# A change to a kernel

A Trainium2 kernel in Tile for eight cores. Each change is traced through the code before it is run; then its result is given, and at the end why.

## The inputs

From the reference program:

~~~python
D_MODEL = 1024
BATCH = 1
SEQ = 128
DEPTH = 2
DEC_BATCH = 1
DEC_SEQ = 512
PAST_LEN = 128
GRID_W = 64
MIX_W = D_MODEL
N_HEADS = 4
QK_DIM = 64
V_DIM = 2 * QK_DIM
ATTN_W = N_HEADS * V_DIM
F_GROUPS = 4
F_CH = (MIX_W - ATTN_W) // F_GROUPS
FOURIER_W = F_GROUPS * F_CH
QK_W = N_HEADS * 2 * QK_DIM
IN_W = 2 * QK_W + ATTN_W + FOURIER_W
ROPE_THETA = 10000.0
Q_BLOCK = 128
D_FF = 2816
N_EXPERTS = 8
TOP_K = 2
D_FF_E = 1024
N_DENSE = (DEPTH + 1) // 2
N_MOE = DEPTH // 2
N_MOD = 6
EPS = 1e-6
kernel_name = "hybrid_diffattn_fnet_prefix_dit_step"
_drawn_inputs = setup_float32
def setup_float32(seed: int = 0) -> dict:
    key = jax.random.key(0)
    ks = jax.random.split(key, 24)
    D = D_MODEL
    def nrm(k, shape, s):
        return jax.random.normal(k, shape, jnp.float32) * s
    return {
        "x_prompt": nrm(ks[0], (BATCH, SEQ, D), 1.0),
        "x_sample": nrm(ks[1], (DEC_BATCH, DEC_SEQ, D), 1.0),
        "cache_k": nrm(ks[2], (DEC_BATCH, DEPTH, PAST_LEN, N_HEADS, 2, QK_DIM), 1.0),
        "cache_v": nrm(ks[3], (DEC_BATCH, DEPTH, PAST_LEN, N_HEADS, V_DIM), 1.0),
        "c": nrm(ks[4], (DEC_BATCH, D), 1.0),
        "c_ctx": nrm(ks[5], (D,), 1.0),
        "g_attn_pre": 1.0 + nrm(ks[6], (DEPTH, D), 0.05),
        "g_attn_post": 1.0 + nrm(ks[7], (DEPTH, D), 0.05),
        "g_ffn_pre": 1.0 + nrm(ks[8], (DEPTH, D), 0.05),
        "g_ffn_post": 1.0 + nrm(ks[9], (DEPTH, D), 0.05),
        "w_ada": nrm(ks[10], (DEPTH, D, N_MOD * D), 0.5 * D ** -0.5),
        "b_ada": nrm(ks[11], (DEPTH, N_MOD * D), 0.01),
        "w_in": nrm(ks[12], (DEPTH, D, IN_W), D ** -0.5),
        "lam_params": nrm(ks[13], (DEPTH, 4, QK_DIM), 0.1),
        "g_subln": 1.0 + nrm(ks[14], (DEPTH, V_DIM), 0.05),
        "w_fnet": nrm(ks[15], (DEPTH, F_GROUPS, F_CH, F_CH), F_CH ** -0.5),
        "w_out": nrm(ks[16], (DEPTH, MIX_W, D), MIX_W ** -0.5),
        "w_gate": nrm(ks[17], (N_DENSE, D, D_FF), D ** -0.5),
        "w_up": nrm(ks[18], (N_DENSE, D, D_FF), D ** -0.5),
        "w_down": nrm(ks[19], (N_DENSE, D_FF, D), D_FF ** -0.5),
        "w_router": nrm(ks[20], (N_MOE, D, N_EXPERTS), D ** -0.5),
        "e_gate": nrm(ks[21], (N_MOE, N_EXPERTS, D, D_FF_E), D ** -0.5),
        "e_up": nrm(ks[22], (N_MOE, N_EXPERTS, D, D_FF_E), D ** -0.5),
        "e_down": nrm(ks[23], (N_MOE, N_EXPERTS, D_FF_E, D), D_FF_E ** -0.5),
    }
def setup_float32(seed=0):
    import zlib
    import numpy as np
    out = dict(_drawn_inputs(seed))
    spreads = {}
    factors = {}
    for name, (base, spread) in spreads.items():
        noise = np.random.default_rng([zlib.crc32(name.encode()), seed]).standard_normal(out[name].shape)
        drawn = base * np.exp(spread * noise) if base else spread * noise
        out[name] = __import__('jax').numpy.asarray(drawn.astype(out[name].dtype))
    for name, factor in factors.items():
        out[name] = (out[name] * factor).astype(out[name].dtype)
    return out
def setup_inputs():
    return {k: jnp.asarray(v).astype(jnp.bfloat16) for k, v in setup_float32(0).items()}
~~~

## The kernel

This version passes the check below. Parts that the changes do not touch are left out, as marked.

~~~python
import math
import numpy as np
import ml_dtypes
import concourse.tile as tile
import concourse.bass as bass
from concourse import mybir
from concourse.libnrt import CoreAddress, logical_to_physical_core_id
from concourse.replica_groups import get_dma_mask_from_physical
from concourse.kernels.custom_comms.mesh import tile_mesh_allgather_device, tile_mesh_alltoall_device
BF = mybir.dt.bfloat16
F32 = mybir.dt.float32
U32 = mybir.dt.uint32
I32 = mybir.dt.int32
AF = mybir.ActivationFunctionType
OP = mybir.AluOpType
AX = mybir.AxisListType
G8 = [list(range(8))]
EPS = 1e-6
CAP = 256
def input_shard_spec():
    ax = ("core_a", "core_b", "hbm")
    return {
        "w_gate": (None, None, ax),
        "w_up": (None, None, ax),
        "w_down": (None, ax, None),
        "e_gate": (None, ax, None, None),
        "e_up": (None, ax, None, None),
        "e_down": (None, ax, None, None),
    }
def _tables():
# ... lines 31 to 39 left out
    cols = np.tile(np.arange(64), 8)
    inv = 1.0 / (10000.0 ** (np.arange(0, 32, 2, dtype=np.float32) / 32))
    def tab(pos):
        ang = pos.astype(np.float32)[:, None] * inv[None, :]
        return np.concatenate([ang, ang], axis=-1)
# ... lines 45 to 48 left out
    R = np.zeros((128, 128))
    for b in range(4):
        for i in range(16):
            R[b * 32 + i, b * 32 + 16 + i] = -1
            R[b * 32 + 16 + i, b * 32 + i] = 1
    ident = np.eye(128)
    cst = np.concatenate([ident, R.T, np.full((128, 128), 1 / 1024), np.full((128, 128), 1 / 128)], 1)
    pc = np.zeros((8, 128, 2), np.float32)
    pc[1::2, :, 0] = 1.0
# ... lines 58 to 62 left out
    mt[:, 256:] = np.arange(CAP)
    f = lambda a: np.ascontiguousarray(a).astype(bf)
    return dict(ft=f(ft), fp=f(fp), fc=f(fc), cs=f(np.stack([cos, sin])), cst=f(cst), pc=pc, mt=f(mt),
                iota=np.tile(np.arange(8, dtype=np.float32), (128, 1)))
def kernel(tc, ins, outs):
    nc = tc.nc
    T = {k: nc.inline_tensor(v, name="tb_" + k) for k, v in _tables().items()}
    pid = nc.sync.partition_id()
    par = pid % 2
    hd = pid // 2
    with tc.sbuf_pool(name="w", bufs=1) as W, tc.sbuf_pool(name="s", bufs=1) as S, \
            tc.sbuf_pool(name="s2", bufs=2) as S2, tc.psum_pool(name="ps", bufs=1) as PS:
        nps = [0]
        def psb(dt=F32, i=None):
            if i is None:
                i = nps[0] % 4
                nps[0] += 1
            return PS.tile([128, 1024 if dt == F32 else 2048], dt, name=f"psb{i}", tag=f"psb{i}")
        dma = nc.sync.dma_start
        def gate(d, *after):
            for i in after:
                tc.add_manual_dep(d.ins, i.ins.name, mybir.DependencyInfo(mybir.DependencyClass.Sync, mybir.DependencyReason.DATA), reason="dma window")
        gates = []
        def gdma(**kw):
            d = nc.sync.dma_start(**kw)
            gate(d, *gates)
            return d
        tab = dict(load=None, users=[])
        def dep(a, b, cls):
            tc.add_manual_dep(a.ins, b.ins.name, mybir.DependencyInfo(cls, mybir.DependencyReason.DATA), reason="act table")
        def after(b, a):
            dep(b, a, mybir.DependencyClass.NoSync)
            return b
        def last_pool():
            return next(i for i in reversed(nc.cur_bb.bb.instructions) if i.engine == mybir.EngineType.Pool)
        def act_table(name):
            t = nc.scalar.preload_act_table_set(name)
            for u in tab["users"]:
                dep(t, u, mybir.DependencyClass.NoSync)
            tab["load"], tab["users"] = t, []
        def act(*a, **kw):
            i = nc.scalar.activation(*a, **kw)
            dep(i, tab["load"], mybir.DependencyClass.NoSync)
            tab["users"].append(i)
            return i
        adma = nc.scalar.dma_start
        crow = W.tile([16, 128], BF, name="crow")
        dma(out=crow[0:8, :], in_=ins["c_ctx"].rearrange("(k p) -> k p", p=128))
        dma(out=crow[8:16, :], in_=ins["c"][0].rearrange("(k p) -> k p", p=128))
        cst = W.tile([128, 512], BF, name="cst")
        cdma = adma(out=cst[:], in_=T["cst"][:, :])
        ident, RT, ones_d, ones_v = cst[:, 0:128], cst[:, 128:256], cst[:, 256:384], cst[:, 384:512]
        wA = W.tile([128, 8, 256], BF, name="wA", tag="wA")
        dma(out=wA[:], in_=ins["w_ada"][0][:, bass.ds(pid * 256, 256)].rearrange("(k p) f -> p k f", p=128))
        rowsA = W.tile([18, 128], BF, name="rowsA")
        adma(out=rowsA[0:16, :], in_=ins["g_attn_pre"].rearrange("l (k p) -> (l k) p", p=128))
        dma(out=rowsA[16:18, :], in_=ins["b_ada"][0, bass.ds(pid * 256, 256)].rearrange("(k p) -> k p", p=128))
        xall = S.tile([128, 5, 1024], BF, name="xall", tag="hn")
        dma(out=xall[:, 0, :], in_=ins["x_prompt"][0])
        for i in range(4):
            dma(out=xall[:, 1 + i, :], in_=ins["x_sample"][0, i * 128:(i + 1) * 128, :])
        rows = W.tile([60, 128], BF, name="rows")
        for j, n in enumerate(("g_attn_post", "g_ffn_pre", "g_ffn_post")):
# ... lines 126 to 131 left out
        def load_win(l, part=(0, 1)):
            if 0 in part:
                w_in.append(W.tile([128, 8, 384], BF, name=f"win{l}", tag=f"win{l}"))
            t = w_in[l]
            src = ins["w_in"][l]
            cols = ((0, 64, pid * 64), (64, 64, pid * 64 + 512), (128, 128, hd * 128 + 1024), (256, 128, hd * 128 + 1536))
            for i, (o, n, s) in enumerate(cols):
                if i // 2 in part:
                    gdma(out=t[:, :, o:o + n], in_=src[:, bass.ds(s, n)].rearrange("(k p) f -> p k f", p=128))
        kc = W.tile([128, 2, 64], BF, name="kc")
        vc = W.tile([128, 2, 128], BF, name="vc")
        cs = W.tile([128, 2, 512], BF, name="cs")
        pc = W.tile([128, 2], F32, name="pc")
        lpt = W.tile([128, 512], BF, name="lpt", tag="lpt")
        def loads_pro():
            load_win(0, (0,))
        def loads_pro2():
            load_win(0, (1,))
            gdma(out=cs[:], in_=T["cs"].rearrange("a p t -> p a t"))
            ckv = ins["cache_k"][0].rearrange("l t h m d -> t l (h m d)")
            cvv = ins["cache_v"][0].rearrange("l t h d -> t l (h d)")
            gdma(out=kc[:], in_=ckv[:, :, bass.ds(pid * 64, 64)])
            gdma(out=vc[:], in_=cvv[:, :, bass.ds(hd * 128, 128)])
            gdma(out=pc[:], in_=T["pc"][bass.ds(pid, 1)].rearrange("a p c -> (a p) c"))
            gdma(out=lpt[:], in_=ins["lam_params"].rearrange("l a d -> (l a d)").partition_broadcast(128))
        w_out = []
        def load_wout(l):
            t = W.tile([128, 8, 1024], BF, name=f"wout{l}", tag="wout")
            for h in (1, 0):
                gdma(out=t[:, 4 * h:4 * h + 4, :], in_=ins["w_out"][l, h * 512:(h + 1) * 512, :].rearrange("(k p) d -> p k d", p=128))
            w_out.append(t)
        def loads_mixer0():
            fT = W.tile([128, 4, 512], BF, name="fT", tag="fT")
            gdma(out=fT[:], in_=T["ft"][bass.ds(par, 1)].rearrange("a (k p) t -> p (a k) t", p=128))
            fP = W.tile([128, 128], BF, name="fP")
            gdma(out=fP[:], in_=T["fp"][bass.ds(par, 1)].rearrange("a p t -> (a p) t"))
            fC = W.tile([128, 128], BF, name="fC")
            gdma(out=fC[:], in_=T["fc"][bass.ds(par, 1)].rearrange("a p t -> (a p) t"))
            wfn = W.tile([128, 2, 128], BF, name="wfn")
            for l in range(2):
                gdma(out=wfn[:, l, :], in_=ins["w_fnet"][l, bass.ds(hd, 1)].rearrange("a p e -> (a p) e"))
            xo = W.tile([80, 1024], BF, name="xo")
            gdma(out=xo[0:16, :], in_=ins["x_prompt"][0, bass.ds(pid * 16, 16), :])
            gdma(out=xo[16:80, :], in_=ins["x_sample"][0, bass.ds(pid * 64, 64), :])
            wBC = W.tile([128, 10240], BF, name="wBC", tag="slA")
            wB = wBC[:, 0:4096].rearrange("p (k f) -> p k f", k=8)
            gdma(out=wB, in_=ins["w_ada"][0][:, bass.ds(pid * 512 + 2048, 512)].rearrange("(k p) f -> p k f", p=128))
            wC = wBC[:, 4096:10240].rearrange("p (k f) -> p k f", k=8)
            load_wout(0)
            wdn = W.tile([128, 8704], BF, name="wdn", tag="slB")
            wg = wdn[:, 0:2816].rearrange("p (k f) -> p k f", k=8)
            gdma(out=wg, in_=ins["w_gate"][0].rearrange("(k p) f -> p k f", p=128))
            wu = wdn[:, 2816:5632].rearrange("p (k f) -> p k f", k=8)
            gdma(out=wu, in_=ins["w_up"][0].rearrange("(k p) f -> p k f", p=128))
            wd = wdn[:, 5632:8704].rearrange("p (k f) -> p k f", k=3)
            return fT, fP, fC, wfn, xo, wB, wC, wg, wu, wd
        def loads_owner0():
            gdma(out=wd[:, 0:2, :], in_=ins["w_down"][0, 0:256, :].rearrange("(k p) d -> p k d", p=128))
            gdma(out=wd[0:96, 2, :], in_=ins["w_down"][0, 256:352, :])
            gdma(out=wC, in_=ins["w_ada"][1][:, bass.ds(pid * 768, 768)].rearrange("(k p) f -> p k f", p=128))
        def loads_ffn0():
            load_win(1)
            wr = W.tile([128, 8, 8], BF, name="wr")
            gdma(out=wr[:], in_=ins["w_router"][0].rearrange("(k p) e -> p k e", p=128))
            sel = W.tile([128, 256 + CAP], BF, name="sel")
            gdma(out=sel[:], in_=T["mt"][:, :])
            iota = W.tile([128, 8], F32, name="iota")
            gdma(out=iota[:], in_=T["iota"][:, :])
            return wr, sel, iota
        def loads_experts(n):
            t = W.tile([128, 8, 1024], BF, name=n, tag={"e_gate": "slA", "e_down": "slB", "e_up": "slC"}[n])
            for h in range(2):
                gdma(out=t[:, 4 * h:4 * h + 4, :], in_=ins[n][0, 0, h * 512:(h + 1) * 512, :].rearrange("(k p) f -> p k f", p=128))
            return t
        epsT = W.tile([128, 1], F32, name="epsT")
        nc.vector.memset(epsT[:], EPS)
        epsT2 = W.tile([128, 1], F32, name="epsT2")
        def warm(n, after, w=512, sync=True, i=None):
            p = psb(i=i)
            for j in range(n):
                m = nc.tensor.matmul(p[:, 0:w], ident, cst[:, 0:w], start=True, stop=True)
                if j == 0:
                    dep(m, after, mybir.DependencyClass.Sync if sync else mybir.DependencyClass.NoSync)
        pcr = psb(BF)
        nc.tensor.transpose(pcr[:, 0:16], crow[:], ident[0:16, 0:16])
        cT = W.tile([128, 2, 8], F32, name="cT")
        nc.vector.tensor_copy(cT[:].rearrange("p a b -> p (a b)"), pcr[:, 0:16])
        ce = W.tile([128, 16], F32, name="ce")
        nc.vector.tensor_scalar(ce[:], cT[:].rearrange("p a b -> p (a b)"), -80.0, None, op0=OP.max)
        act(ce[:], ce[:], AF.Exp, scale=-1.0)
        nc.vector.tensor_scalar(ce[:], ce[:], 1.0, None, op0=OP.add)
        nc.vector.reciprocal(ce[:], ce[:])
        sT = W.tile([128, 4, 8], BF, name="sT")
        warm(10, cdma)
        cv = cT[:].rearrange("p a b -> p (a b)")
        nc.vector.tensor_tensor(cv, cv, ce[:], op=OP.mult)
        nc.vector.tensor_copy(sT[:, 0:2, :].rearrange("p a b -> p (a b)"), cv)
        nc.vector.tensor_tensor(sT[:, 2:4, :].rearrange("p a b -> p (a b)"), cv, sT[:, 0:2, :].rearrange("p a b -> p (a b)"), op=OP.subtract)
        ss = W.tile([128, 5], F32, name="ss")
        junk = S.tile([128, 1024], BF, name="junk", tag="hT")
        rs0 = W.tile([128, 5], F32, name="rs0")
        junk2 = S.tile([128, 1024], BF, name="junk2", tag="e1")
        hS = W.tile([128, 8, 512], BF, name="hS", tag="hS")
        hP = W.tile([128, 8, 128], BF, name="hP")
        G1 = W.tile([128, 8, 2], F32, name="G1")
        def ss_x(i):
            if i % 2 == 0:
                return act(junk[:], xall[:, i, :], AF.Square, accum_out=ss[:, i:i + 1])
            else:
                return nc.vector.scalar_tensor_tensor(junk2[:], xall[:, i, :], 1.0, xall[:, i, :], op0=OP.mult, op1=OP.mult, accum_out=ss[:, i:i + 1])
        ss_x(0)
        s1_ = ss_x(1)
        prow = psb(BF)
        nc.tensor.transpose(prow[:, 0:18], rowsA[:], ident[0:18, 0:18])
        vecA = W.tile([128, 18], F32, name="vecA")
        after(nc.vector.tensor_copy(vecA[:], prow[:, 0:18]), s1_)
        vec = W.tile([128, 60], F32, name="vec")
        def vec_rest():
            p = psb(BF)
            nc.tensor.transpose(p[:, 0:60], rows[:], ident[0:60, 0:60])
            nc.vector.tensor_copy(vec[:], p[:, 0:60])
        def gvec(j, l):
            return vecA[:, 8 * l:8 * l + 8] if j == 0 else vec[:, 16 * j + 8 * l - 16:16 * j + 8 * l - 8]
        def mod_blocks(out, w, n, bias):
            return mod_add(out, mod_mm(w, n), n, bias)
        def mod_mm(w, n):
            p = psb(i=1)
            for i in range(n):
                for k in range(8):
                    nc.tensor.matmul(p[:, 4 * i:4 * i + 4], w[:, k, i * 128:(i + 1) * 128], sT[:, :, k], start=k == 0, stop=k == 7)
            return p
        def mod_add(out, p, n, bias):
            pi = p[:, 0:4 * n].rearrange("p (i c) -> p i c", c=4)
            nc.vector.tensor_tensor(out, pi[:, :, 0:2], bias.unsqueeze(2).broadcast_to([128, n, 2]), op=OP.add)
            return nc.vector.tensor_tensor(out, out, pi[:, :, 2:4], op=OP.add)
        mA = W.tile([128, 2, 2], F32, name="mA")
        gA = mod_blocks(mA[:], wA, 2, vecA[:, 16:18])
        mAr = W.tile([128, 8, 2, 2], F32, name="mAr")
        tile_mesh_allgather_device(tc, mAr[:], mA[:], "R p i c -> S p R i c", replica_groups=G8)
        mA16 = mAr[:].rearrange("p r i c -> p (r i) c")
        loads_pro()
        warm(8, gA)
        prb = W.tile([128, 1], F32, name="prb")
        gates[:] = [nc.gpsimd.tensor_copy(prb[:], mAr[:, 7, 1, 1:2])]
        loads_pro2()
        def rs_x(sl):
            act(rs0[:, sl], ss[:, sl], AF.Ln, bias=epsT[:], scale=1.0 / 1024)
            return act(rs0[:, sl], rs0[:, sl], AF.Exp, scale=-0.5)
        def mul_x(i):
            return nc.vector.tensor_scalar(xall[:, i, :], xall[:, i, :], rs0[:, i:i + 1], None, op0=OP.mult)
        ss_x(2)
        rs_x(slice(0, 2))
        s3_ = ss_x(3)
        after(mul_x(0), s3_)
        m1_ = mul_x(1)
        r23 = rs_x(slice(2, 4))
        g1_ = nc.vector.scalar_tensor_tensor(G1[:], mA16[:, 8:16, :], 1.0, gvec(0, 0).unsqueeze(2).broadcast_to([128, 8, 2]), op0=OP.add, op1=OP.mult)
        after(g1_, m1_)
        after(ss_x(4), r23)
        rs_x(slice(4, 5))
        for i in (2, 3, 4):
            after(mul_x(i), g1_)
        def put_h(o, pw, k, c, on_act):
            if on_act:
                act(o, pw, AF.Identity, scale=G1[:, k, c:c + 1], bias=mA16[:, k, c:c + 1])
            else:
                nc.vector.tensor_scalar(o, pw, G1[:, k, c:c + 1], mA16[:, k, c:c + 1], op0=OP.mult, op1=OP.add)
        for half in range(2):
            p = psb(BF, i=half)
            for k in range(4 * half, 4 * half + 4):
                nc.tensor.transpose(p[:, (k % 4) * 128:(k % 4) * 128 + 128], xall[:, 0, k * 128:(k + 1) * 128], ident)
            for k in range(4 * half, 4 * half + 4):
                put_h(hP[:, k, :], p[:, (k % 4) * 128:(k % 4) * 128 + 128], k, 0, half == 0)
        pq0 = psb(i=0)
        def pq0_mm(k):
            nc.tensor.matmul(pq0[:, 0:512], w_in[0][:, k, 0:128], hS[:, k, :], start=k == 0, stop=k == 7)
        for tag, ks, on_act, qs in ((2, (0, 1), 0, ()), (3, (2, 3), 1, ()), (1, (4, 5), 0, (0, 1)), (2, (6,), 0, (2,)), (3, (7,), 1, (4, 3, 5, 6, 7))):
            p = psb(BF, i=tag)
            for j in range(4):
                for k in ks:
                    nc.tensor.transpose(p[:, (k % 2) * 1024 + j * 128:(k % 2) * 1024 + j * 128 + 128], xall[:, 1 + j, k * 128:(k + 1) * 128], ident)
            for k in ks:
                put_h(hS[:, k, :], p[:, (k % 2) * 1024:(k % 2) * 1024 + 512], k, 1, on_act)
            for k in qs:
                pq0_mm(k)
        vec_rest()
        fT, fP, fC, wfn, xo, wB, wC, wg, wu, wd = loads_mixer0()
        EE = [None, None]
        def expand(name, m, j, g=None, plus1=False):
            v = m[:, 8 * j:8 * j + 8, :]
            E = W.tile([128, 8, 5], F32, name=name)
            if plus1:
                pr = W.tile([128, 8, 2], F32, name=name + "p")
                nc.gpsimd.tensor_scalar(pr[:], v, 1.0, None, op0=OP.add)
                v = pr[:]
            for (a, b), c in (((0, 1), 0), ((1, 5), 1)):
                vb = v[:, :, c:c + 1].broadcast_to([128, 8, b - a])
                if g is None:
                    nc.gpsimd.tensor_copy(E[:, :, a:b], vb)
                else:
                    nc.gpsimd.tensor_tensor(E[:, :, a:b], vb, g.unsqueeze(2).broadcast_to([128, 8, b - a]), op=OP.mult)
            return E
        def q4(v):
            return v.rearrange("p d (g q) -> p d g q", q=16)
        def b4(E, d0, d1):
            return E[:, d0:d1, :].unsqueeze(3).broadcast_to([128, d1 - d0, 5, 16])
        def ada_B():
            m = W.tile([128, 4, 2], F32, name="mB4")
            mod_blocks(m[:], wB, 4, vec[:, 50:54])
            mr = W.tile([128, 8, 4, 2], F32, name="mBr")
            tile_mesh_allgather_device(tc, mr[:], m[:], "R p i c -> S p R i c", replica_groups=G8)
            mB = mr[:].rearrange("p r i c -> p (r i) c")
            EE[0] = dict(ga=expand("ga0", mB, 0, gvec(1, 0)), g2=expand("g20", mB, 2, gvec(2, 0), True),
                         s2=expand("s20", mB, 1), gf=expand("gf0", mB, 3, gvec(3, 0)))
        def ada_C(p):
            m = W.tile([128, 6, 2], F32, name="mC6")
            mod_add(m[:], p, 6, vec[:, 54:60])
            mr = W.tile([128, 8, 6, 2], F32, name="mCr")
            tile_mesh_allgather_device(tc, mr[:], m[:], "R p i c -> S p R i c", replica_groups=G8)
            mC = mr[:].rearrange("p r i c -> p (r i) c")
            EE[1] = dict(g1=expand("g11", mC, 1, gvec(0, 1), True), s1=expand("s11", mC, 0),
                         ga=expand("ga1", mC, 2, gvec(1, 1)), g2=expand("g21", mC, 4, gvec(2, 1), True),
                         s2=expand("s21", mC, 3), gf=expand("gf1", mC, 5, gvec(3, 1)))
        lsc = W.tile([128, 2], F32, name="lsc")
        def lam_calc():
            lpv = lpt[:].rearrange("p (a b d) -> p a b d", b=2, d=64)
            lpp = W.tile([128, 4, 64], F32, name="lpp")
            nc.vector.tensor_tensor(lpp[:], lpv[:, :, 0, :], lpv[:, :, 1, :], op=OP.mult)
            lps = W.tile([128, 4], F32, name="lps")
            nc.vector.tensor_reduce(lps[:], lpp[:], axis=AX.X, op=OP.add)
            act(lps[:], lps[:], AF.Exp)
            for l in range(2):
                li = 0.8 - 0.6 * math.exp(-0.3 * l)
                nc.vector.tensor_tensor(lsc[:, l:l + 1], lps[:, 2 * l + 1:2 * l + 2], lps[:, 2 * l:2 * l + 1], op=OP.subtract)
                nc.vector.tensor_scalar(lsc[:, l:l + 1], lsc[:, l:l + 1], -1.0 - li, None, op0=OP.add)
                nc.vector.tensor_scalar(lsc[:, l:l + 1], lsc[:, l:l + 1], pc[:, 0:1], 1.0, op0=OP.mult, op1=OP.add)
        KT = [W.tile([64, 640], BF, name=f"KT{l}") for l in range(2)]
        MG = [W.tile([128, 128], BF, name=f"MG{l}") for l in range(2)]
        def kt_ctx(p):
            for l in range(2):
                nc.tensor.matmul(p[0:64, 128 * l:128 * l + 128], kc[:, l, :], ident)
                nc.vector.tensor_copy(KT[l][:, 512:640], p[0:64, 128 * l:128 * l + 128])
        def mg_calc(p):
            for l in range(2):
                nc.tensor.matmul(p[:, 256 + 128 * l:384 + 128 * l], fC[:], wfn[:, l, :])
                nc.scalar.copy(MG[l][:], p[:, 256 + 128 * l:384 + 128 * l])
        def v2(t):
            return t[:].rearrange("p (c d) t -> p c (d t)", c=2)
        def pv(p):
            return p[:].rearrange("p (c f) -> p c f", c=2)[:, :, 0:320]
        last_mm = [None]
        def rstd_of(sq, name, n=8, w=80, one=None):
            p = psb()
            for k in range(n):
                last_mm[0] = nc.tensor.matmul(p[:, 0:w], one if one is not None else ones_d, sq[:, k, :], start=k == 0, stop=k == n - 1)
            rl = S2.tile([128, w], F32, name="rl" + name, tag=f"rl{w}")
            rs = S2.tile([128, w], F32, name="rs" + name, tag=f"rs{w}")
            act(rl[:], p[:, 0:w], AF.Ln, bias=epsT[:])
            act(rs[:], rl[:], AF.Exp, scale=-0.5)
            return rs
        VP = ((nc.vector, 0, 6), (nc.gpsimd, 6, 8))
        def bro(rs, n):
            return rs[:].unsqueeze(1).broadcast_to([128, n, 80])
        def post_stats(pieces, GE):
            sq = S2.tile([128, 8, 80], BF, name="sq", tag="sq")
            t = S.tile([128, 8, 80], F32, name="pt", tag="pt")
            for p, d0, d1 in pieces:
                pw = p.rearrange("p (d t) -> p d t", t=80)
                act(sq[:, d0:d1, :], pw, AF.Square)
                nc.vector.tensor_tensor(q4(t[:, d0:d1, :]), q4(pw), b4(GE, d0, d1), op=OP.mult)
            return t, rstd_of(sq, "post")
        s0x = W.tile([128, 80], F32, name="s0x")
        XG = W.tile([128, 8, 80], F32, name="XG")
        def prep_stat(i=None, on_dve=True, sq_on_dve=False):
            sq = S2.tile([128, 8, 80], BF, name="sq", tag="sq")
            if sq_on_dve:
                nc.vector.tensor_tensor(sq[:], xT[:], xT[:], op=OP.mult)
            else:
                act(sq[:], xT[:], AF.Square)
            p = psb(i=i)
            for k in range(8):
                nc.tensor.matmul(p[:, 0:80], ones_d, sq[:, k, :], start=k == 0, stop=k == 7)
            if on_dve:
                nc.vector.tensor_copy(s0x[:], p[:, 0:80])
            else:
                nc.scalar.copy(s0x[:], p[:, 0:80])
        def prep_gain(GE, parts):
            for e, d0, d1 in parts:
                e.tensor_tensor(q4(XG[:, d0:d1, :]), q4(xT[:, d0:d1, :]), b4(GE, d0, d1), op=OP.mult)
        def norm_pair(pieces, GA, GE, SE, out, nwarm, i=None, lo=None, half=None, summed=None, fill=None):
            sq = S2.tile([128, 8, 80], BF, name="sq", tag="sq")
            sw = S.tile([128, 8, 80], BF, name="sw", tag="cat")
            su = S.tile([128, 8, 80], BF, name="su", tag="zT")
            t = S.tile([128, 8, 80], F32, name="pt", tag="pt")
            B = S.tile([128, 8, 80], F32, name="nB")
            st = psb(i=i)
            st2 = psb(i=None if i is None else i + 1)
            def stat(src, o, d0, d1, first, last):
                for k in range(d0, d1):
                    last_mm[0] = nc.tensor.matmul((st2 if o else st)[:, o:o + 80], ones_d, src[:, k, :], start=first and k == 0, stop=last and k == 7)
                    if summed and o == 0 and k == 0:
                        after(last_mm[0], summed)
            q = None
            for p, d0, d1 in pieces:
                pw = p.rearrange("p (d t) -> p d t", t=80)
                nc.vector.tensor_tensor(q4(t[:, d0:d1, :]), q4(pw), b4(GA, d0, d1), op=OP.mult)
                q = act(sq[:, d0:d1, :], pw, AF.Square)
                after(act(sw[:, d0:d1, :], t[:, d0:d1, :], AF.Square), q)
                stat(sq, 0, d0, d1, True, True)
            rl = S2.tile([128, 80], F32, name="rlp", tag="rl80")
            rs = S2.tile([128, 80], F32, name="rsp", tag="rs80")
            iq = S.tile([128, 80], F32, name="iq")
            act(rl[:], st[:, 0:80], AF.Ln, bias=epsT[:])
            act(rs[:], rl[:], AF.Exp, scale=-0.5)
            act(iq[:], rl[:], AF.Exp, scale=-1.0)
            for e, d0, d1 in VP:
                e.tensor_tensor(su[:, d0:d1, :], xT[:, d0:d1, :], t[:, d0:d1, :], op=OP.mult)
                bi = e.tensor_tensor(q4(B[:, d0:d1, :]), q4(t[:, d0:d1, :]), b4(GE, d0, d1), op=OP.mult)
                if e is nc.vector:
                    bv = bi
            stat(su, 160, 0, 8, True, False)
            stat(sw, 80, 0, 8, False, True)
            if fill:
                fill()
            warm(nwarm, last_mm[0], w=256, sync=False)
            v = S.tile([128, 80], F32, name="nv")
            v2_ = S.tile([128, 80], F32, name="nv2")
            after(nc.vector.scalar_tensor_tensor(v[:], st2[:, 160:240], 2.0, rs[:], op0=OP.mult, op1=OP.mult), bv)
            nc.vector.tensor_tensor(v2_[:], st2[:, 80:160], iq[:], op=OP.mult)
            nc.vector.tensor_tensor(v[:], v[:], s0x[:], op=OP.add)
            nc.vector.tensor_tensor(v[:], v[:], v2_[:], op=OP.add)
            vi = nc.vector.tensor_scalar(v[:], v[:], 0.0, None, op0=OP.max)
            rl2 = S2.tile([128, 80], F32, name="rlq", tag="rl80")
            rs2 = S2.tile([128, 80], F32, name="rsq", tag="rs80")
            act(rl2[:], v[:], AF.Ln, bias=epsT[:])
            act(rs2[:], rl2[:], AF.Exp, scale=-0.5)
            prev = {nc.vector: vi, nc.gpsimd: None}
            parts = ((nc.vector, 0, 3), (nc.gpsimd, 3, 4), (nc.vector, 4, 8)) if half else ((nc.vector, 0, 3), (nc.gpsimd, 3, 4), (nc.vector, 4, 7), (nc.gpsimd, 7, 8))
            for e, d0, d1 in parts:
                b = B[:, d0:d1, :]
                j = e.tensor_tensor(b, b, bro(rs, d1 - d0), op=OP.mult)
                if prev[e]:
                    after(j, prev[e])
                e.tensor_tensor(b, b, XG[:, d0:d1, :], op=OP.add)
                e.tensor_tensor(b, b, bro(rs2, d1 - d0), op=OP.mult)
                prev[e] = e.tensor_tensor(q4(out[:, d0:d1, :]), q4(b), b4(SE, d0, d1), op=OP.add)
                if d0 == 3 and half:
                    half(0)
            if half:
                half(1)
            if lo is not None:
                for e, d0, d1 in ((nc.vector, 0, 5), (nc.gpsimd, 5, 8)):
                    b = B[:, d0:d1, :]
                    j = e.tensor_tensor(q4(b), q4(b), b4(SE, d0, d1), op=OP.add)
                    after(j, prev[e])
                    prev[e] = e.tensor_tensor(lo[:, d0:d1, :], b, out[:, d0:d1, :], op=OP.subtract)
            def update(last=None):
                j = nc.vector.tensor_tensor(t[:], t[:], bro(rs, 8), op=OP.mult)
                after(j, last or prev[nc.vector])
                nc.vector.tensor_tensor(xT[:], xT[:], t[:], op=OP.add)
            return update
        def mixer(l, early, late, ha=None):
            w = w_in[l]
            vf = S.tile([128, 5, 256], BF, name="vf")
            kv = S.tile([128, 192], BF, name="kv", tag=f"kv{l}")
            e1 = S.tile([128, 8, 2, 80], BF, name="e1", tag="e1")
            qk = S.tile([128, 512], BF, name="qk")
            qp = S.tile([64, 128], BF, name="qp")
            kp = S.tile([64, 128], BF, name="kp")
            t1 = S.tile([128, 512], BF, name="t1")
            t2 = S.tile([128, 512], BF, name="t2")
            QT = S.tile([64, 512], BF, name="QT")
            zT = S.tile([128, 640], BF, name="zT", tag="zT")
            pT = S.tile([128, 5, 512], BF, name="pT", tag="hT")
            pTp = S.tile([128, 128], BF, name="pTp")
            b3 = psb(i=3)
            def vf_tile(i, p):
                for k in range(8):
                    if i == 0:
                        nc.tensor.matmul(p, hP[:, k, :], w[:, k, 64:384], start=k == 0, stop=k == 7)
                    else:
                        nc.tensor.matmul(p, hS[:, k, (i - 1) * 128:i * 128], w[:, k, 128:384], start=k == 0, stop=k == 7)
                if i == 0:
                    nc.scalar.copy(vf[:, 0, :], p[:, 64:320])
                    nc.scalar.copy(kv[:], p[:, 0:192])
                else:
                    nc.scalar.copy(vf[:, i, :], p)
            if ha is None:
                rS = lambda k: hS[:, k, :]
                rP = lambda k: hP[:, k, :]
                oS_ = lambda p: p[:, 0:512]
                oP_ = lambda p: p[:, 512:640]
            else:
                rS = lambda k: ha[:, k // 4, :, k % 4, 16:80]
                rP = lambda k: ha[:, k // 4, :, k % 4, 0:16]
                oS_ = lambda p: p[:, 0:512].rearrange("p (r t) -> p r t", r=8)
                oP_ = lambda p: p[:, 512:640].rearrange("p (r t) -> p r t", r=8)
            pq = psb(i=0) if l else pq0
            for k in range(8 if l else 0):
                nc.tensor.matmul(oS_(pq), w[:, k, 0:128], rS(k), start=k == 0, stop=k == 7)
# ... lines 532 to 548 left out
            def scores(i, p):
                if i == 0:
                    nc.tensor.matmul(p[:, 0:128], qp[:], kp[:])
                else:
                    q = QT[:, (i - 1) * 128:i * 128]
                    nc.tensor.matmul(p[:, 0:512], q, KT[l][:, 0:512])
                    nc.tensor.matmul(p[:, 512:640], q, KT[l][:, 512:640])
                return p
            ix = {}
            def softmax(i, p):
                n = 128 if i == 0 else 640
                st = S2.tile([128, 4], F32, name="st", tag="st")
                ix[i, "mx"] = nc.vector.tensor_reduce(st[:, 0:1], p[:, 0:n], axis=AX.X, op=OP.max, negate=True)
                pe = S2.tile([128, 640], BF, name="pe", tag="pe")
                ix[i, "ex"] = act(pe[:, 0:n], p[:, 0:n], AF.Exp, bias=st[:, 0:1], accum_out=st[:, 1:2])
                nc.vector.reciprocal(st[:, 2:3], st[:, 1:2])
                dg = S2.tile([128, 128], BF, name="dg", tag="dg")
                ix[i, "dg"] = nc.vector.tensor_scalar(dg[:], ident, st[:, 2:3], lsc[:, l:l + 1], op0=OP.mult, op1=OP.mult)
                return pe, dg
            def transp(i, pe, dg, pt, split=False):
                nk = 1 if i == 0 else 5
                for k in range(nk):
# ... lines 571 to 583 left out
            def pvm(i):
                sl = slice((i - 1) * 128, i * 128)
                for k in range(5):
                    vv = vf[:, 1 + k, 0:128] if k < 4 else vc[:, l, :]
                    last_mm[0] = nc.tensor.matmul(b3[:, sl], vv, pT[:, k, sl], start=k == 0, stop=k == 4)
# ... lines 589 to 633 left out
            r1 = S.tile([128, 8, 2, 80], BF, name="r1")
# ... lines 635 to 637 left out
            oS = S.tile([128, 4, 80], F32, name="oS")
            cat = S.tile([128, 8, 80], BF, name="cat", tag="cat")
            oi = nc.vector.tensor_tensor(oS[:], rv[:, :, 0, 0, :], rv[:, :, 1, 0, :], op=OP.add)
            nc.vector.tensor_tensor(cat[:, 4:8, :], rv[:, :, 0, 1, :], rv[:, :, 1, 1, :], op=OP.add)
            sqo = S.tile([128, 1, 320], BF, name="sqo")
# ... lines 643 to 645 left out
            gs = W.tile([128, 1], F32, name=f"gs{l}")
# ... lines 647 to 658 left out
        def caches(l, kv):
            kvr = S.tile([128, 8, 192], BF, name="kvr")
            tile_mesh_allgather_device(tc, kvr[:], kv[:], "R p f -> S p R f", replica_groups=G8)
            dma(out=outs[2][0, l].rearrange("t h m d -> t (h m) d"), in_=kvr[:, :, 0:64])
            dma(out=outs[3][0, l], in_=kvr[:].rearrange("p (h m) c -> p h m c", m=2)[:, :, 0, 64:192])
        def ffn(hall, wgt, wut, wdt, tiles, gate=None, mid=None):
            n = len(tiles)
            hT = S.tile([128, 8, 2, 320], BF, name="hT", tag="hT")
            for grp in (tiles[0:2], tiles[2:]):
# ... lines 668 to 677 left out
                for (o, m), (pg, pu) in zip(grp, acc):
                    f = tiles.index((o, m))
                    sg = S2.tile([128, 2, 320], BF, name="sg", tag="sg")
# ... lines 681 to 683 left out
            yt = S.tile([128, 5120], BF, name="y", tag="hn")
# ... lines 685 to 704 left out
        PC = ((0, 5), (5, 8))
        def ypieces(yt):
            return [yt[:, 640 * a:640 * b].rearrange("p (r d t) -> p r d t", r=8, t=80) for a, b in PC]
        class Scatter:
            def __init__(self):
                for h, (d0, d1) in enumerate(PC):
                    rrs[h] = S.tile([128, 8, d1 - d0, 80], BF, name=f"rr{h}", tag=f"rr{h}")
                self.outs = [rrs[h][:].rearrange("p s d t -> p s (d t)") for h in range(2)]
                self.cm = tc.collective(replica_groups=G8, shared_outs=self.outs, sems=2, stream="rs")
                self.cc = self.cm.__enter__()
            def send(self, y, h):
                inc = self.cc.remote_dma_broadcast_einops(self.outs[h], y[h].rearrange("p s d t -> p s (d t)"),
                                                          remote_sem=self.cc.sems[h], rearrange="R P S F -> S P R F")
                self.cc.wait_inc(self.cc.sems[h], inc, acquire=[self.outs[h]])
            def close(self):
                self.cm.__exit__(None, None, None)
        sum_mm = [None]
        def rs_sum(after, nw=6):
            if nw:
                warm(nw, after)
            out = []
            for c, (a, b) in enumerate(PC):
                pp = psb()
                for s in range(8):
                    sum_mm[0] = nc.tensor.matmul(pp[:, 0:80 * (b - a)], ident, rrs[c][:, s, :, :].rearrange("p d t -> p (d t)"), start=s == 0, stop=s == 7)
                out.append((pp[:, 0:80 * (b - a)], a, b))
            return out
        def allgather(h):
            ha = S.tile([128, 2, 8, 4, 80], BF, name="ha", tag="hn")
            def half(j):
                tile_mesh_allgather_device(tc, ha[:, j], h[:, 4 * j:4 * j + 4, :], "R p d t -> S p R d t", replica_groups=G8, stream=f"ag{j}")
            return ha, half
        xT = W.tile([128, 8, 80], F32, name="xT")
        def late0(e1last):
            p = psb(BF, i=2)
            for k in range(8):
                nc.tensor.transpose(p[:, k * 80:(k + 1) * 80], xo[:, k * 128:(k + 1) * 128], ident[0:80, 0:80])
            after(nc.vector.tensor_copy(xT[:].rearrange("p d t -> p (d t)"), p[:, 0:640]), e1last)
            prep_gain(EE[0]["g2"], ((nc.gpsimd, 0, 8),))
            prep_stat(3, False)
        kv0, oi, pp = mixer(0, ada_B, late0)
        h2 = S2.tile([128, 8, 80], BF, name="h2", tag="h2")
        ha, half = allgather(h2)
        gates[:] = [oi]
        loads_owner0()
        pC = []
        norm_pair(pp, EE[0]["ga"], EE[0]["g2"], EE[0]["s2"], h2, 28, 2, half=half, fill=lambda: pC.append(mod_mm(wC, 6)))()
        ada_C(pC[0])
        act_table("silu_and_others")
        hm = nc.vector.tensor_copy(epsT2[:], ha[:, 1, 7, 3, 79:80])
        gates[:] = [hm]
        wr, sel, iota = loads_ffn0()
        eu = loads_experts("e_up")
        def mid1():
            prep_stat(sq_on_dve=True)
            prep_gain(EE[1]["g1"], VP)
        pp = ffn(ha, wg, wu, wd, [(0, 128), (128, 128), (256, 96)], mid=mid1)
        h2 = S2.tile([128, 8, 80], BF, name="h2", tag="h2")
        ha, half = allgather(h2)
        norm_pair(pp, EE[0]["gf"], EE[1]["g1"], EE[1]["s1"], h2, 40, half=half, summed=sum_mm[0])()
        with tc.issue_after(last_pool()):
            caches(0, kv0)
        prep_gain(EE[1]["g2"], ((nc.gpsimd, 0, 8),))
        for j in range(2):
            nc.scalar.copy(hP[:, 4 * j:4 * j + 4].rearrange("p d (r t) -> p r d t", r=8), ha[:, j, :, :, 0:16])
# ... lines 770 to 774 left out
        eg = loads_experts("e_gate")
        kv1, oi, pp = mixer(1, lambda: prep_stat(1, False), lambda e: None, ha)
        gates[:] = [oi]
        ed = loads_experts("e_down")
        h2 = S2.tile([128, 8, 80], BF, name="h2", tag="h2")
        h2lo = W.tile([128, 8, 80], BF, name="h2lo", tag="h2lo")
        x_update = norm_pair(pp, EE[1]["ga"], EE[1]["g2"], EE[1]["s2"], h2, 16, 2, h2lo)
        hnTM = [W.tile([128, 5, 512], BF, name=f"hnTM{j}", tag=f"win{j}") for j in range(2)]
        hnt = [W.tile([80, 512], BF, name=f"hnt{j}", tag=("lpt", "fo")[j]) for j in range(2)]
        pl = psb(i=2)
        def send_tokens(j):
            tile_mesh_allgather_device(tc, hnTM[j][:], hnt[j].rearrange_multi_partition("(j p) d -> j p d", p=16), "R j p d -> S (R p) j d", replica_groups=G8, stream=f"ag{j}")
        for j in range(2):
            ptm = psb(BF, i=j)
            for k in range(4):
                tk = nc.tensor.transpose(ptm[0:80, k * 128:(k + 1) * 128], h2[:, 4 * j + k, :], ident)
            hc = nc.scalar.copy(hnt[j][:], ptm[0:80, 0:512])
            send_tokens(j)
# ... lines 793 to 796 left out
        lg = W.tile([80, 8], F32, name="lg")
        mx = W.tile([80, 8], F32, name="mx")
        nc.vector.max(mx[:], pl[0:80, 0:8])
        gw = W.tile([80, 4], F32, name="gw")
# ... lines 801 to 804 left out
        mi = W.tile([80, 8], U32, name="mi")
        nc.vector.max_index(mi[:], mx[:], lg[:])
        mf = W.tile([80, 8], F32, name="mf")
        nc.vector.tensor_copy(mf[:], mi[:])
        ga = W.tile([80, 8], F32, name="ga")
        gb = W.tile([80, 8], F32, name="gb")
        gt = W.tile([80, 8], F32, name="gt")
# ... lines 812 to 817 left out
        warm(14, hk, w=256, sync=False)
        gr = W.tile([128, 5], F32, name="gr")
        tile_mesh_alltoall_device(tc, gr[:], gt.rearrange_multi_partition("(j p) e -> j p e", p=16), "R j p S -> S (R p) j", replica_groups=G8, stream="gates")
        tri, one1, iot = sel[:, 0:128], sel[:, 128:256], sel[:, 256:256 + CAP]
        mk = W.tile([128, 5], F32, name="mk")
        nc.vector.tensor_scalar(mk[:], gr[:], 0.0, None, op0=OP.is_gt)
        mkb = W.tile([128, 5], BF, name="mkb")
        nc.vector.tensor_copy(mkb[:], mk[:])
        cm = W.tile([128, 6], BF, name="cm")
        nc.vector.memset(cm[:, 0:1], 0.0)
        nc.vector.tensor_tensor_scan(cm[:, 1:6], mk[:], mk[:], 0.0, op0=OP.add, op1=OP.bypass)
        pp = psb()
        nc.tensor.matmul(pp[:, 0:6], one1, cm[:], start=True, stop=False)
        pk = nc.tensor.matmul(pp[:, 0:5], tri, mkb[:], start=False, stop=True)
        warm(10, pk, w=256, sync=False)
        pos = W.tile([128, 6], F32, name="pos")
        nc.vector.tensor_copy(pos[:], pp[:, 0:6])
        cnt = W.tile([1, 1], I32, name="cnt")
        pos_i = nc.vector.tensor_copy(cnt[:], pos[0:1, 5:6])
        xs = W.tile([128, 13, CAP], BF, name="xs", tag="hS")
        xg, Sm = xs[:, 0:8], xs[:, 8:13]
        Sg = W.tile([128, 5, CAP], BF, name="Sg", tag="fT")
        hE = S.tile([128, 8, CAP], BF, name="hE", tag="hT")
        yE = W.tile([128, CAP // 128, 1024], BF, name="yE", tag="wA")
        ST = S.tile([128, CAP // 128, 640], BF, name="ST", tag="e1")
        yt = S.tile([128, 5120], BF, name="y", tag="hn")
        y = ypieces(yt)
        xhl = [W.tile([128, 8, 80], BF, name=f"xhl{n}", tag=("xhi", "h2lo")[n]) for n in range(2)]
        def expert_block(s0, ns):
            nst = ns // 128
            if s0:
                ps = S2.tile([128, 5], F32, name="ps", tag="ps")
# ... lines 850 to 875 left out
            for f in range(8):
# ... lines 877 to 880 left out
                sg = S2.tile([128, CAP], BF, name="sgE", tag="sg")
# ... lines 882 to 926 left out
        xTM = W.tile([80, 1024], F32, name="xTM", tag="wA")
# ... lines 928 to 934 left out
        t = S.tile([128, 8, 80], BF, name="tb", tag="cat")
        sq = S2.tile([128, 8, 80], BF, name="sq", tag="sq")
# ... lines 937 to 945 left out
        rs = W.tile([80, 2], F32, name="rsf")
# ... lines 947 to 953 left out
        fo = [W.tile([80, 512], BF, name=f"fo{j}", tag=("lpt", "fo")[j]) for j in range(2)]
# ... lines 955 to 977 left out
~~~

## The check

Each version is built for the chip and then run in the instruction-level simulator with its race detector on. The run must end, and the outputs must be finite and agree with the reference within bounds. A version can fail by a data race, a semaphore race, a deadlock, NaN or inf, wrong values, a read of memory that it has not written, or a refusal by the build. The simulator fills memory that was never written with NaN and refuses most reads of bytes that still belong to an earlier tile. Tile gives a tile its slot at its first write; tiles of one tag take their slots in the order in which the code first writes them, while other ready work may be reordered; a deadlock over slots is found when the kernel is built. The race detector takes semaphore waits and drains, with what follows from them, as order. Queue order serves between TensorE's matmuls and transposes, except in the row-tile case below; on another engine it does not order a compute instruction's write after an earlier compute instruction's read, whatever the distance. It also counts as data races, when nothing orders them, two engines on one PSUM bank and 32-partition quadrant, reads included; two matmuls from different row tiles of one tiling mode into one bank and quadrant; and two Pool instructions in which different Q7 cores both read or both write the same 16 partitions, the cores being counted from each operand's start partition. A wait on an engine's compute instruction covers its earlier compute instructions. Most reads of SBUF or PSUM bytes last written under another tensor's name are refused, padding included.

## Change 1, to the kernel above

~~~diff
--- before.py
+++ after.py
@@ -83,6 +83,7 @@
             for i in after:
                 tc.add_manual_dep(d.ins, i.ins.name, mybir.DependencyInfo(mybir.DependencyClass.Sync, mybir.DependencyReason.DATA), reason="dma window")
         gates = []
+        last_mm = [None]
         def gdma(**kw):
             d = nc.sync.dma_start(**kw)
             gate(d, *gates)
@@ -186,9 +187,9 @@
             wd = wdn[:, 5632:8704].rearrange("p (k f) -> p k f", k=3)
             return fT, fP, fC, wfn, xo, wB, wC, wg, wu, wd
         def loads_owner0():
+            gdma(out=wC, in_=ins["w_ada"][1][:, bass.ds(pid * 768, 768)].rearrange("(k p) f -> p k f", p=128))
             gdma(out=wd[:, 0:2, :], in_=ins["w_down"][0, 0:256, :].rearrange("(k p) d -> p k d", p=128))
             gdma(out=wd[0:96, 2, :], in_=ins["w_down"][0, 256:352, :])
-            gdma(out=wC, in_=ins["w_ada"][1][:, bass.ds(pid * 768, 768)].rearrange("(k p) f -> p k f", p=128))
         def loads_ffn0():
             load_win(1)
             wr = W.tile([128, 8, 8], BF, name="wr")
@@ -209,7 +210,7 @@
         def warm(n, after, w=512, sync=True, i=None):
             p = psb(i=i)
             for j in range(n):
-                m = nc.tensor.matmul(p[:, 0:w], ident, cst[:, 0:w], start=True, stop=True)
+                m = last_mm[0] = nc.tensor.matmul(p[:, 0:w], ident, cst[:, 0:w], start=True, stop=True)
                 if j == 0:
                     dep(m, after, mybir.DependencyClass.Sync if sync else mybir.DependencyClass.NoSync)
         pcr = psb(BF)
@@ -253,17 +254,20 @@
         def gvec(j, l):
             return vecA[:, 8 * l:8 * l + 8] if j == 0 else vec[:, 16 * j + 8 * l - 16:16 * j + 8 * l - 8]
         def mod_blocks(out, w, n, bias):
-            return mod_add(out, mod_mm(w, n), n, bias)
+            return mod_add(out, mod_mm(w, n)[0], n, bias)[1]
         def mod_mm(w, n):
             p = psb(i=1)
+            first = None
             for i in range(n):
                 for k in range(8):
-                    nc.tensor.matmul(p[:, 4 * i:4 * i + 4], w[:, k, i * 128:(i + 1) * 128], sT[:, :, k], start=k == 0, stop=k == 7)
-            return p
+                    m = nc.tensor.matmul(p[:, 4 * i:4 * i + 4], w[:, k, i * 128:(i + 1) * 128], sT[:, :, k], start=k == 0, stop=k == 7)
+                    first = first or m
+            last_mm[0] = m
+            return p, first
         def mod_add(out, p, n, bias):
             pi = p[:, 0:4 * n].rearrange("p (i c) -> p i c", c=4)
-            nc.vector.tensor_tensor(out, pi[:, :, 0:2], bias.unsqueeze(2).broadcast_to([128, n, 2]), op=OP.add)
-            return nc.vector.tensor_tensor(out, out, pi[:, :, 2:4], op=OP.add)
+            j = nc.vector.tensor_tensor(out, pi[:, :, 0:2], bias.unsqueeze(2).broadcast_to([128, n, 2]), op=OP.add)
+            return j, nc.vector.tensor_tensor(out, out, pi[:, :, 2:4], op=OP.add)
         mA = W.tile([128, 2, 2], F32, name="mA")
         gA = mod_blocks(mA[:], wA, 2, vecA[:, 16:18])
         mAr = W.tile([128, 8, 2, 2], F32, name="mAr")
@@ -343,9 +347,9 @@
             mB = mr[:].rearrange("p r i c -> p (r i) c")
             EE[0] = dict(ga=expand("ga0", mB, 0, gvec(1, 0)), g2=expand("g20", mB, 2, gvec(2, 0), True),
                          s2=expand("s20", mB, 1), gf=expand("gf0", mB, 3, gvec(3, 0)))
-        def ada_C(p):
+        def ada_C(p, prior):
             m = W.tile([128, 6, 2], F32, name="mC6")
-            mod_add(m[:], p, 6, vec[:, 54:60])
+            after(mod_add(m[:], p, 6, vec[:, 54:60])[0], prior)
             mr = W.tile([128, 8, 6, 2], F32, name="mCr")
             tile_mesh_allgather_device(tc, mr[:], m[:], "R p i c -> S p R i c", replica_groups=G8)
             mC = mr[:].rearrange("p r i c -> p (r i) c")
@@ -379,7 +383,6 @@
             return t[:].rearrange("p (c d) t -> p c (d t)", c=2)
         def pv(p):
             return p[:].rearrange("p (c f) -> p c f", c=2)[:, :, 0:320]
-        last_mm = [None]
         def rstd_of(sq, name, n=8, w=80, one=None):
             p = psb()
             for k in range(n):
@@ -451,9 +454,12 @@
                     bv = bi
             stat(su, 160, 0, 8, True, False)
             stat(sw, 80, 0, 8, False, True)
+            wi = 0 if i == 2 else None
             if fill:
-                fill()
-            warm(nwarm, last_mm[0], w=256, sync=False)
+                warm(5, last_mm[0], w=256, sync=False, i=wi)
+                lw = last_mm[0]
+                after(fill()[1], lw)
+            warm(nwarm, last_mm[0], w=256, sync=False, i=wi)
             v = S.tile([128, 80], F32, name="nv")
             v2_ = S.tile([128, 80], F32, name="nv2")
             after(nc.vector.scalar_tensor_tensor(v[:], st2[:, 160:240], 2.0, rs[:], op0=OP.mult, op1=OP.mult), bv)
@@ -488,7 +494,7 @@
             def update(last=None):
                 j = nc.vector.tensor_tensor(t[:], t[:], bro(rs, 8), op=OP.mult)
                 after(j, last or prev[nc.vector])
-                nc.vector.tensor_tensor(xT[:], xT[:], t[:], op=OP.add)
+                return nc.vector.tensor_tensor(xT[:], xT[:], t[:], op=OP.add)
             return update
         def mixer(l, early, late, ha=None):
             w = w_in[l]
@@ -748,8 +754,11 @@
         gates[:] = [oi]
         loads_owner0()
         pC = []
-        norm_pair(pp, EE[0]["ga"], EE[0]["g2"], EE[0]["s2"], h2, 28, 2, half=half, fill=lambda: pC.append(mod_mm(wC, 6)))()
-        ada_C(pC[0])
+        def fill():
+            pC.append(mod_mm(wC, 6))
+            return pC[0]
+        up = norm_pair(pp, EE[0]["ga"], EE[0]["g2"], EE[0]["s2"], h2, 28, 2, half=half, fill=fill)()
+        ada_C(pC[0][0], up)
         act_table("silu_and_others")
         hm = nc.vector.tensor_copy(epsT2[:], ha[:, 1, 7, 3, 79:80])
         gates[:] = [hm]
~~~

### Trace

**1. The hunks.**
- `last_mm = [None]` moves to the top of `kernel`.
- `loads_owner0`: the `wC` load (tag slA) is issued before the two `wd` loads (tag slB).
- `warm`: each matmul is also stored in `last_mm[0]`.
- `mod_mm`, `mod_add`: pairs are returned, and `mod_blocks` indexes them; `mod_mm` stores its last matmul. PSUM tag psb1 stays.
- `ada_C(p, prior)`: the first add gets a NoSync edge from `prior`.
- The later `last_mm` definition goes.
- `norm_pair`: with `fill`, five extra matmuls run first; with `i == 2` the warms use psb0 instead of the next cyclic tag.
- `update` returns its last add.
- The call site uses a `fill()` function that returns the pair and passes `up` to `ada_C`.

**2. Names and return values.** Is `last_mm` bound before use? The first `warm(10, cdma)` and the first `mod_blocks` come after the new definition, and `rstd_of`, `stat`, `pvm` close over the same list. `mod_blocks` takes `mod_mm(w, n)[0]`, the tile, and returns `mod_add(...)[1]`, the second add. So `gA` is still the instruction that finishes `mA`, and `warm(8, gA)` depends on the same one. In `fill`, `pC[0]` is `(p, first)`; `fill()[1]` is an instruction and `ada_C(pC[0][0], up)` gets the tile. `first = first or m` keeps trip i=0, k=0; the idiom `last or prev[nc.vector]` also takes an instruction as a truth value. All printed callers match the new shapes.

**3. The reordered DMA.** Can `wC` overwrite something still read? `wC` is `wBC[:, 4096:10240]`: 8 × 768 = 6144 columns, end 10240. `wB` is 0:4096, so the regions are disjoint, and `ada_B` reads only `wB`. `wd` is in another tile, columns 5632:8704. All three loads keep the same `gates`. The readers wait on the tile dependencies that Tile derives, not on issue order, so the swap changes timing alone.

**4. `warm` and the dependency on itself.** In `warm(5, last_mm[0], ...)` the argument is evaluated before the call, so `after` is the last `sw` matmul, with k=7. At j=0, `last_mm[0]` becomes m, but the edge uses `after`. No self edge. For the final warm, the argument is the last of `mod_mm`: n=6, 6 × 8 = 48 matmuls, i=5, k=7. Edges in the chain sw → warm 5 → mod_mm → warm 28 all point to earlier instructions on TensorE. NoSync suffices because none of these edges carries data.

Left-out lines that read `last_mm[0]` may now get a later matmul than before. It is still one already traced, so the edge cannot point forward.

**5. PSUM slots in the first `norm_pair`.** Each `psb` is 1024 × 4 = 4096 bytes, two banks; four tags fill eight banks. `st` is psb2, `st2` psb3, `fill` writes psb1, and both warms write psb0. Could a slot wait close a cycle?
- psb0: the warm-5 tile may replace a `pp` piece or older tile. The piece's readers are `nc.vector.tensor_tensor(q4(t...` and `act(sq...`, both traced above the warm, needing nothing from it. The warm-28 tile replaces the warm-5 tile, which has no reader.
- psb1: the same for `mod_mm`, as with its old explicit `i=1`.
- psb2 and psb3: `st2` is read by `v` and `v2_`, while the warms no longer claim either tag.

The psb1 tile lives until both adds in `ada_C`. No psb1 tile is created between `fill()` and `ada_C`: the printed parts use only psb0 there, and `half` creates none in `psb`. So a longer life for psb1 blocks nothing that the adds need.

**6. The edge `up` → first add.** Both are VectorE instructions. `up` is the `xT` add, which needs `t`, `rs` and, through `after`, `prev[nc.vector]`. Those lead to `rs2`, `v`, `st2`, then the `su` and `sw` matmuls. None waits for `mC6` or the psb1 tile. Later `ffn` matmuls that take psb1 wait for the adds, and the adds wait for nothing from `ffn`. The second add reads `out` from the first and the same PSUM tile; Tile supplies that wait. Since `xT` and `m` are separate tiles, NoSync leaves no hazard uncovered. No cycle.

**7. Accumulation bits.** `stat(su, 160, ..., True, False)` then `stat(sw, 80, ..., False, True)` use one bank of psb3, where the sw group relies on the cleared bits. Does a new start=True matmul fall there? The Trainium skill's page PSUM — Partial Sum Buffer says that a first matmul clears the bits of the whole bank in the quadrants it writes. The warms write psb0 columns 0:256 and `mod_mm` psb1 columns 0:24, so neither touches psb3. Within `mod_mm` each group of eight ends before the next starts, so a clear hits only finished sums, whose data survives.

**8. PSUM collisions.** Would TensorE writes to psb0 or psb1 meet a VectorE or ScalarE read of the same bank? Old readers are waited for at slot release; new readers of psb1, the two adds, depend on the matmuls that wrote it. DVE reads psb3 while TensorE warms psb0: different banks. All operands span 128 rows, so row tiles do not differ.

**9. The counter `nps`.** This is the indirect effect. The first and third `norm_pair` no longer advance `nps` at their warm, so cyclic tags after the first shift by one, and after the third by two in all. Can a shifted tile deadlock against a fixed tag?
- Second `norm_pair`: `st`, `st2` and the warm are consecutive, after two consecutive `pp` tiles. `st` and `st2` avoid both; the warm takes the tag of the first piece, whose readers precede it. This holds for every phase.
- Third: the `pp` pieces come from `mixer(1)` and lie on psb0 and psb1. `st` and `st2` are on psb2 and psb3, so their slots do not wait for the pieces' two readers, on VectorE and ScalarE. These need the `w_out` matmuls of `mixer(1)`, never `st`, so other ready work proceeds. The psb0 warm comes after all piece readers.
- Router: `pl` on psb2 is read by `nc.vector.max` before `warm(14, hk, ...)` takes a cyclic tag; then `pp` and `warm(10, ...)` are consecutive and differ.
- `mixer(1)`, `ffn` and `expert_block` hold cyclic uses in lines left out. `b3` (psb3) and `pq` (psb0) are fixed there; whether a shifted cyclic tile falls inside their lives cannot be read from print.

**10. Space.** No SBUF or PSUM tile is added, only one more instance of tag psb0. Warm operands `ident` and `cst` were written by `cdma` and are never rewritten.

**11. Weighing.** No printed line gives a race, a cycle or changed arithmetic. The riskiest new access is the delayed read of psb1 in `ada_C`; it closes at `warm(nwarm, ..., i=wi)` with `wi = 0`, which keeps that tag free until the adds. The remainder is the shifted phase of `nps` in unseen parts, which would most likely show as a deadlock over slots. The forecast is a pass.

Verdict before the run: it passes the check (chance of passing: 85 in 100).

### Result

The version passed the check.

## Why change 1 passed

A near version deadlocked:

~~~text
concourse.bass_interp.DeadlockException: Deadlock detected!
Core 0, ins I-794, InstMatmult from kernel.py::263 deadlocked waiting for instruction I-841, InstMatmult from kernel.py::263 to start in instruction I-794
Core 0, ins I-795, InstMatmult from kernel.py::263 deadlocked waiting for instruction I-794, InstMatmult from kernel.py::263 to start in instruction I-795
Core 0, ins I-803, InstMatmult from kernel.py::263 deadlocked waiting for instruction I-801, InstMatmult from kernels/tile_own_8
~~~

From that version to this one:

~~~diff
--- before.py
+++ after.py
@@ -458,5 +458,6 @@
             if fill:
                 warm(5, last_mm[0], w=256, sync=False, i=wi)
-                after(fill()[1], last_mm[0])
+                lw = last_mm[0]
+                after(fill()[1], lw)
             warm(nwarm, last_mm[0], w=256, sync=False, i=wi)
             v = S.tile([128, 80], F32, name="nv")
~~~

The dependency added around `fill()` was the easiest place to break. `fill()` runs `mod_mm(wC, 6)`, whose new line `last_mm[0] = m` overwrites the shared list entry, so the bound of the edge must be read beforehand. `lw = last_mm[0]` does that after `warm(5, ...)`. `after(fill()[1], lw)` then makes the first `mod_mm` matmul follow the last warm matmul, which is earlier on TensorE.

The near version wrote `after(fill()[1], last_mm[0])`. Python evaluates arguments from left to right, so `fill()` had already stored the last of the 48 matmuls (6 × 8), and the first was made to follow the last. The message shows this: I-794 waits for I-841 to start, both matmuls from one source line, 47 ids apart, and I-795 waits for I-794. A later matmul on the same engine thus waits for an earlier one that waits for it. The message names the pair; the rule comes from the code's evaluation order and the new store.

The kernel before the change had no such edge, and its `mod_mm` did not store into `last_mm`. What the near version would do on a chip is not run, and the passing simulator run settles nothing there.

The trace in hindsight. The forecast was right. Step 4 decided it: its chain "sw → warm 5 → mod_mm → warm 28" is correct for this version. However, it explained only the evaluation of the `warm` arguments; it used the overwrite of `last_mm[0]` by `mod_mm` for the final warm, but never tested why `after(fill()[1], lw)` needs `lw`, and step 11 named the psb1 read in `ada_C` as the riskiest access instead. Step 10 is false in "only one more instance of tag psb0": three requests with `i=0` (two in the first `norm_pair`, one in the third) replace two cyclic ones, so one instance is added over all PSUM tags. Step 9's open doubt about shifted `nps` tags in `mixer`, `ffn` and `expert_block`, and step 4's remark on left-out readers of `last_mm[0]`, rested on left-out lines; the pass settles them for this check. The reason that step 4 gives there, "It is still one already traced, so the edge cannot point forward", is false as a rule: in the near version the last `mod_mm` matmul was already traced when the edge was made, and the edge from the first one still pointed forward.

To carry over. When a dependency call takes both the result of a function that emits instructions and a shared "last instruction" variable, check argument evaluation order and whether the function rewrites that variable; if it does, the earlier instruction has to be read before the function runs, for example saved before the call.
